# A change to a kernel

A Trainium2 kernel in Tile for eight cores. Each change is traced through the code before it is run; then its result is given, and at the end why.

## The inputs

From the reference program:

~~~python
D_MODEL = 1024
BATCH = 1
SEQ = 2048
DEPTH = 1
DEC_BATCH = 1
DEC_SEQ = 2048
PAST_LEN = 128
HEAD_DIM = 64
N_HEADS = 8
N_KV_HEADS = 2
Q_PER_KV = N_HEADS // N_KV_HEADS
ATTN_WIDTH = N_HEADS * HEAD_DIM
KV_WIDTH = N_KV_HEADS * HEAD_DIM
N_FGROUPS = 8
FGROUP_DIM = 64
F_WIDTH = N_FGROUPS * FGROUP_DIM
MIX_WIDTH = ATTN_WIDTH + F_WIDTH
IN_WIDTH = ATTN_WIDTH + 2 * KV_WIDTH + ATTN_WIDTH + F_WIDTH + F_WIDTH
PLE_DIM = 256
GRID_W = 64
Q_BLOCK = 128
ROPE_THETA = 10000.0
EPS = 1e-6
kernel_name = "hybrid_gqa_fnet_encoder"
_drawn_inputs = setup_float32
def setup_float32(seed: int = 0) -> dict:
    key = jax.random.key(0)
    ks = jax.random.split(key, 16)
    f32 = jnp.float32
    nrm = lambda k, shape, s: jax.random.normal(k, shape, f32) * s
    return {
        "x_prompt": nrm(ks[0], (BATCH, SEQ, D_MODEL), 1.0),
        "x_sample": nrm(ks[1], (DEC_BATCH, DEC_SEQ, D_MODEL), 1.0),
        "p_prompt": nrm(ks[2], (DEPTH, BATCH, SEQ, PLE_DIM), 1.0),
        "p_sample": nrm(ks[3], (DEPTH, DEC_BATCH, DEC_SEQ, PLE_DIM), 1.0),
        "g_norm": 1.0 + nrm(ks[4], (DEPTH, D_MODEL), 0.02),
        "w_in": nrm(ks[5], (DEPTH, D_MODEL, IN_WIDTH), D_MODEL ** -0.5),
        "g_q": 1.0 + nrm(ks[6], (DEPTH, HEAD_DIM), 0.02),
        "g_k": 1.0 + nrm(ks[7], (DEPTH, HEAD_DIM), 0.02),
        "w_fmix": nrm(ks[8], (DEPTH, N_FGROUPS, FGROUP_DIM, FGROUP_DIM), FGROUP_DIM ** -0.5),
        "w_out": nrm(ks[9], (DEPTH, MIX_WIDTH, D_MODEL), MIX_WIDTH ** -0.5),
        "g_ple": 1.0 + nrm(ks[10], (DEPTH, D_MODEL), 0.02),
        "w_ple_gate": nrm(ks[11], (DEPTH, D_MODEL, D_MODEL), D_MODEL ** -0.5),
        "w_ple": nrm(ks[12], (DEPTH, PLE_DIM, D_MODEL), PLE_DIM ** -0.5),
        "g_final": 1.0 + nrm(ks[13], (D_MODEL,), 0.02),
    }
def setup_float32(seed=0):
    import zlib
    import numpy as np
    out = dict(_drawn_inputs(seed))
    spreads = {}
    factors = {'g_norm': 7.738,
     'g_q': 8.0,
     'g_k': 8.0,
     'g_ple': 64.0,
     'g_final': 7.503,
     'p_prompt': 2.987,
     'p_sample': 2.979,
     'w_ple_gate': 4.461,
     'w_ple': 2.982}
    for name, (base, spread) in spreads.items():
        noise = np.random.default_rng([zlib.crc32(name.encode()), seed]).standard_normal(out[name].shape)
        drawn = base * np.exp(spread * noise) if base else spread * noise
        out[name] = __import__('jax').numpy.asarray(drawn.astype(out[name].dtype))
    for name, factor in factors.items():
        out[name] = (out[name] * factor).astype(out[name].dtype)
    return out
def setup_inputs():
    return {k: jnp.asarray(v).astype(jnp.bfloat16) for k, v in setup_float32(0).items()}
~~~

## The kernel

This version passes the check below.

~~~python
import numpy as np
import concourse.bass as bass
import concourse.tile as tile
from concourse import mybir
from concourse.libnrt import (
    TRN2_NUM_CORES_PER_NODE,
    PhysicalAddress,
    get_dma_mask_from_physical,
    logical_to_physical_core_id,
)
F16 = mybir.dt.float16
F32 = mybir.dt.float32
BF16 = mybir.dt.bfloat16
ALU = mybir.AluOpType
ACTF = mybir.ActivationFunctionType
AX = mybir.AxisListType
GROUP = [list(range(8))]
N, D, EPS = 2048, 1024, 1e-6
def input_shard_spec():
    return {}
def _tables():
    rows = N // 64
    inv = 10000.0 ** (-np.arange(16, dtype=np.float64) / 16)
    row = np.repeat(np.arange(rows), 64)[:, None] * inv[None]
    col = np.tile(np.arange(64), rows)[:, None] * inv[None]
    ang = np.concatenate([row, row, col, col], -1)
    cos, sin = np.cos(ang), np.sin(ang)
    sgn = np.where((np.arange(64) // 16) % 2 == 0, -1.0, 1.0)
    sin = sin * sgn
    rope = np.zeros((8, 128, 2, 2, 64), np.float16)
    i = np.arange(128)
    for j in range(8):
        for ab, tok in enumerate((128 * j + i, 1920 - 128 * j + i)):
            rope[j, :, ab, 0] = cos[tok]
            rope[j, :, ab, 1] = sin[tok]
    cs = np.zeros((8, 128, 8, 2, 129), np.float16)
    cx = np.zeros((8, 8, 2, 129), np.float16)
    sc = 1.0 / np.sqrt(N)
    for j in range(8):
        k = 128 * j + np.arange(129)
        for r in range(8):
            n = 128 * r + i
            th = 2 * np.pi * ((n[:, None] * k[None]) % N) / N
            cs[j, :, r, 0] = np.cos(th) * sc
            cs[j, :, r, 1] = np.sin(th) * sc
            th = 2 * np.pi * (((1920 - 128 * r) * k) % N) / N
            cx[j, r, 0] = np.cos(th) * sc
            cx[j, r, 1] = np.sin(th) * sc
    ch = np.zeros((64, 3, 4, 128), np.float16)
    nq = np.zeros((64, 8, 8), np.float16)
    cp = np.arange(64)
    for s in range(4):
        for c in range(32):
            a = 2 * np.pi * ((c * cp) % 64) / 64
            ch[:, 0, s, 32 * s + c] = np.cos(a) / 16
            ch[:, 1, s, 32 * s + c] = np.sin(a) / 16
            ch[:, 2, s, 32 * s + c] = -np.sin(a) / 16
    for g in range(8):
        nq[:, g, g] = np.where(cp % 2 == 0, 1.0, -1.0) / 16
    return rope, cs, cx, ch, nq, np.eye(128, dtype=np.float16)
def _senders():
    node = TRN2_NUM_CORES_PER_NODE
    plans = []
    for parity in (0, 1):
        phys = [logical_to_physical_core_id(lg, parity, trn_type="TRN2") for lg in range(node)]
        plans.append({ps: (lg % 8, phys[lg - lg % 8], get_dma_mask_from_physical(ps, phys[lg - lg % 8])) for lg, ps in enumerate(phys)})
    return plans
def kernel(tc, ins, outs):
    nc = tc.nc
    rope_d, cs_d, cx_d, ch_d, nq_d, id_d = [nc.inline_tensor(t, name=f"tbl{i}") for i, t in enumerate(_tables())]
    xs = [ins["x_prompt"], ins["x_sample"]]
    ps = [ins["p_prompt"], ins["p_sample"]]
    w_in = ins["w_in"][0].rearrange("(a p) c -> p a c", p=128)
    j = nc.sync.partition_id()
    offs = [j * 128, j * (-128) + 1920]
    from contextlib import ExitStack
    es = ExitStack()
    with es:
        P = es.enter_context(tc.tile_pool(name="persist", bufs=1))
        DR = es.enter_context(tc.tile_pool(name="dr", bufs=1, space=bass.MemoryType.DRAM))
        PS = es.enter_context(tc.tile_pool(name="ps", bufs=1, space=bass.MemoryType.PSUM))
        WK = es.enter_context(tc.tile_pool(name="wk", bufs=2))
        st = ExitStack()
        S1 = st.enter_context(tc.tile_pool(name="s1", bufs=1))
        W1 = st.enter_context(tc.tile_pool(name="w1", bufs=2))
        def misc(shape, dt=F32):
            return PS.tile(shape, dt, tag="m", bufs=1, name="m")
        def big(shape, dt=F32):
            return PS.tile(shape, dt, tag="S", bufs=3, name="S")
        us = S1.tile([128, 4, 1024], F16, name="us")
        ue = S1.tile([128, 8, 2, 128], F16, name="ue")
        uo = S1.tile([128, 8, 2, 128], F16, name="uo")
        wf = S1.tile([128, 8, 512], BF16, name="wf")
        wkv = S1.tile([128, 8, 256], BF16, name="wkv")
        wfc = S1.tile([128, 8, 520], F16, name="wfc")
        wq = S1.tile([128, 8, 512], BF16, name="wq")
        uT = S1.tile([128, 8, 512], F16, name="uT")
        wga = S1.tile([128, 8, 512], BF16, name="wga")
        wgf = S1.tile([128, 8, 512], BF16, name="wgf")
        ident = P.tile([128, 128], F16, name="ident")
        nc.scalar.dma_start(out=ident[:], in_=id_d[:, :])
        gn = P.tile([128, 8], BF16, name="gn")
        nc.scalar.dma_start(out=gn[:], in_=ins["g_norm"][0].rearrange("(a p) -> p a", p=128))
        xr = P.tile([128, 4, 1024], BF16, name="xr")
        for s in range(2):
            for ab in range(2):
                nc.sync.dma_start(out=xr[:, s * 2 + ab], in_=xs[s][0, bass.ds(offs[ab], 128), :])
        nc.sync.dma_start(out=wkv[:], in_=w_in[:, :, 512:768])
        rope = S1.tile([128, 2, 2, 64], F16, name="rope")
        nc.sync.dma_start(out=rope[:], in_=rope_d[bass.ds(j, 1)].rearrange("o p a b c -> (o p) a b c"))
        gqk = P.tile([128, 2, 64], BF16, name="gqk")
        nc.scalar.dma_start(out=gqk[:, 0], in_=ins["g_q"][0].partition_broadcast(128))
        nc.scalar.dma_start(out=gqk[:, 1], in_=ins["g_k"][0].partition_broadcast(128))
        nc.sync.dma_start(out=wf[:], in_=w_in[:, :, 1280:1792])
        nc.sync.dma_start(out=wq[:], in_=w_in[:, :, 0:512])
        pT = P.tile([128, 2, 512], BF16, name="pT")
        for s in range(2):
            for ab in range(2):
                b = s * 2 + ab
                nc.sync.dma_start_transpose(out=pT[:, :, b * 128:(b + 1) * 128], in_=ps[s][0, 0, bass.ds(offs[ab], 128), :])
        nc.sync.dma_start(out=wga[:], in_=w_in[:, :, 768:1280])
        gple = P.tile([128, 8], BF16, name="gple")
        wfm = P.tile([64, 8, 64], BF16, name="wfm")
        cht = P.tile([64, 3, 4, 128], F16, name="cht")
        nqt = P.tile([64, 8, 8], F16, name="nqt")
        cst = P.tile([128, 8, 2, 129], F16, name="cst")
        cxt = P.tile([8, 2, 129], F16, name="cxt")
        mhalf = P.tile([128, 16], F32, name="mhalf")
        nc.gpsimd.memset(mhalf[:], -0.5)
        mone = P.tile([128, 16], F32, name="mone")
        nc.gpsimd.memset(mone[:], -1.0)
        kvs = S1.tile([128, 1032], F16, name="kvs")
        kva = P.tile([128, 8, 1032], F16, name="kva")
        gs = S1.tile([128, 2, 520], F16, name="gs")
        gall = P.tile([128, 8, 1040], F16, name="gall")
        vview = kvs[:, 512:1032].rearrange("p (b k c) -> p b k c", b=4, k=2)
        nc.gpsimd.memset(vview[:, :, :, 64:65], 2.0)
        wv = wf[:].rearrange("p a (g c) -> p a g c", g=8)
        cosv = wfc[:, :, 0:256].rearrange("p a (g c) -> p a g c", g=8)
        sinv = wfc[:, :, 264:520].rearrange("p a (g c) -> p a g c", g=8)
        nc.gpsimd.memset(sinv[:, :, :, 0:1], 0.0)
        ones = S1.tile([128, 512], BF16, name="ones")
        nc.vector.memset(ones[:], 0.0)
        gn32 = P.tile([128, 8], F32, name="gn32")
        nc.vector.tensor_copy(out=gn32[:], in_=gn[:])
        qz = P.tile([128, 8, 512], F16, name="qz")
        region = tc.manual_schedule(engines={mybir.EngineType.PE, mybir.EngineType.DVE, mybir.EngineType.Activation, mybir.EngineType.Pool})
        region.__enter__()
        wup = misc([128, 512])
        for _ in range(14):
            nc.tensor.matmul(wup[:], lhsT=ones[:, 0:128], rhs=ones[:], start=True, stop=True)
        ssx = P.tile([128, 4], F32, name="ssx")
        m4 = P.tile([128, 4], F32, name="m4")
        r4 = P.tile([128, 4], F32, name="r4")
        jx = S1.tile([128, 2, 1024], BF16, name="jx")
        def square(b, eng):
            if eng is nc.scalar:
                nc.scalar.activation(out=jx[:, 0], in_=xr[:, b], func=ACTF.Square, accum_out=ssx[:, b:b + 1])
            else:
                nc.vector.scalar_tensor_tensor(out=jx[:, 1], in0=xr[:, b], scalar=1.0, in1=xr[:, b], op0=ALU.mult, op1=ALU.mult, accum_out=ssx[:, b:b + 1])
        def rnorm(s):
            c = slice(2 * s, 2 * s + 2)
            nc.vector.tensor_scalar(out=m4[:, c], in0=ssx[:, c], scalar1=1.0 / D, scalar2=EPS, op0=ALU.mult, op1=ALU.add)
            nc.gpsimd.tensor_tensor(out=r4[:, c], in0=m4[:, c], in1=mhalf[:, 0:2], op=ALU.pow)
        def scale(s):
            for b in (2 * s, 2 * s + 1):
                nc.vector.tensor_scalar(out=us[:, b], in0=xr[:, b], scalar1=r4[:, b:b + 1], scalar2=None, op0=ALU.mult)
        pxs = {}
        def trans(s):
            px = big([128, 8, 2, 128], F16)
            for ab in range(2):
                for a in range(8):
                    nc.tensor.transpose(px[:, a, ab], us[:, 2 * s + ab, a * 128:(a + 1) * 128], ident[:])
            pxs[s] = px
        def evac(s):
            px = pxs[s]
            for a in range(8):
                o, i = uT[:, a, s * 256:(s + 1) * 256], px[:, a].rearrange("p b t -> p (b t)")
                if a >= 4:
                    nc.scalar.activation(out=o, in_=i, func=ACTF.Copy, scale=gn32[:, a:a + 1])
                else:
                    nc.vector.tensor_scalar(out=o, in0=i, scalar1=gn32[:, a:a + 1], scalar2=None, op0=ALU.mult)
        tab = S1.tile([128, 2, 2, 2, 64], F16, name="tab")
        v = lambda a: a.rearrange("p (k h c) -> p k h c", k=2, h=2)
        def tabs(t):
            for ab in range(2):
                nc.vector.tensor_tensor(out=tab[:, t, ab, 0], in0=rope[:, ab, 0], in1=gqk[:, t], op=ALU.mult)
                nc.vector.tensor_tensor(out=v(tab[:, t, ab, 1]), in0=v(rope[:, ab, 1]), in1=v(gqk[:, t])[:, :, ::-1], op=ALU.mult)
        pks = {}
        def kvmm(s):
            pk = big([128, 2, 256])
            for ab in range(2):
                for a in range(8):
                    nc.tensor.matmul(pk[:, ab], lhsT=uT[:, a, s * 256 + ab * 128:s * 256 + ab * 128 + 128], rhs=wkv[:, a], start=a == 0, stop=a == 7)
            pks[s] = pk
        rot = lambda a: a.rearrange("p n (k h c) -> p n k h c", k=2, h=2)[:, :, :, ::-1]
        kst = {}
        def knorm(s):
            pkk = pks[s][:, :, 0:128]
            sq = W1.tile([128, 4, 64], F32, tag="ksq", name="ksq")
            nc.scalar.activation(out=sq[:].rearrange("p (b h) c -> p b (h c)", b=2), in_=pkk, func=ACTF.Square)
            nc.scalar.copy(out=vview[:, 2 * s:2 * s + 2, :, 0:64], in_=pks[s][:, :, 128:256].rearrange("p b (h c) -> p b h c", h=2))
            kr = W1.tile([128, 4, 64], F16, tag="kr", name="kr")
            nc.vector.tensor_copy(out=kr[:].rearrange("p (b h) c -> p b (h c)", b=2), in_=pkk)
            ss = W1.tile([128, 4], F32, tag="kss", name="kss")
            nc.vector.tensor_reduce(out=ss[:], in_=sq[:], axis=AX.X, op=ALU.add)
            nc.vector.tensor_scalar(out=ss[:], in0=ss[:], scalar1=1.0 / 64, scalar2=EPS, op0=ALU.mult, op1=ALU.add)
            rs = W1.tile([128, 4], F32, tag="krs", name="krs")
            nc.gpsimd.tensor_tensor(out=rs[:], in0=ss[:], in1=mhalf[:, 0:4], op=ALU.pow)
            kt1 = W1.tile([128, 4, 64], F16, tag="kt1", name="kt1")
            kt2 = W1.tile([128, 4, 64], F16, tag="kt2", name="kt2")
            for ab in range(2):
                bs = slice(ab * 2, ab * 2 + 2)
                nc.vector.tensor_tensor(out=kt1[:, bs], in0=kr[:, bs], in1=tab[:, 1, ab, 0].unsqueeze(1).to_broadcast([128, 2, 64]), op=ALU.mult)
                nc.vector.tensor_tensor(out=rot(kt2[:, bs])[:, :, :, ::-1], in0=rot(kr[:, bs]), in1=v(tab[:, 1, ab, 1]).unsqueeze(1).to_broadcast([128, 2, 2, 2, 16]), op=ALU.mult)
            nc.vector.tensor_tensor(out=kt1[:], in0=kt1[:], in1=kt2[:], op=ALU.add)
            kst[s] = kt1, rs
        def kfin(s):
            kt1, rs = kst[s]
            kn = W1.tile([128, 4, 64], F16, tag="kn", name="kn")
            nc.vector.tensor_tensor(out=kn[:], in0=kt1[:], in1=rs[:].unsqueeze(2).to_broadcast([128, 4, 64]), op=ALU.mult)
            pt = misc([128, 2, 128], F16)
            for b in range(2):
                nc.tensor.transpose(pt[:, b], kn[:, b * 2:b * 2 + 2].rearrange("p h c -> p (h c)"), ident[:])
            nc.vector.tensor_copy(out=kvs[:, s * 256:s * 256 + 256].rearrange("p (b t) -> p b t", b=2), in_=pt[:])
        def fold_w(aa, e):
            for a in aa:
                e.tensor_tensor(out=cosv[:, a, :, 1:32], in0=wv[:, a, :, 1:32], in1=wv[:, a, :, 63:32:-1], op=ALU.add)
                e.tensor_tensor(out=sinv[:, a, :, 1:32], in0=wv[:, a, :, 1:32], in1=wv[:, a, :, 63:32:-1], op=ALU.subtract)
        def fold_u(s):
            A = uT[:, :, s * 256:s * 256 + 128]
            B = uT[:, :, s * 256 + 128:s * 256 + 256]
            nc.vector.tensor_tensor(out=ue[:, :, s, 1:128], in0=A[:, :, 1:128], in1=B[:, :, 127:0:-1], op=ALU.add)
            nc.vector.tensor_tensor(out=uo[:, :, s, 1:128], in0=A[:, :, 1:128], in1=B[:, :, 127:0:-1], op=ALU.subtract)
            nc.vector.tensor_copy(out=ue[:, :, s, 0:1], in_=A[:, :, 0:1])
            nc.vector.tensor_copy(out=uo[:, :, s, 0:1], in_=A[:, :, 0:1])
        def gmm(s):
            pg = big([128, 2, 512])
            for t, (u_, lo, n_) in enumerate(((ue, 0, 264), (uo, 264, 256))):
                for a in range(8):
                    nc.tensor.matmul(pg[:, t, 0:n_], lhsT=u_[:, a, s], rhs=wfc[:, a, lo:lo + n_], start=a == 0, stop=a == 7)
                nc.scalar.copy(out=gs[:, s, lo:lo + n_], in_=pg[:, t, 0:n_])
        gx = S1.tile([2, 520], F16, name="gx")
        def gxmm():
            px = big([2, 2, 512])
            for t, (lo, n_) in enumerate(((0, 264), (264, 256))):
                for a in range(8):
                    nc.tensor.matmul(px[:, t, 0:n_], lhsT=uT[:, a, 128::256], rhs=wfc[:, a, lo:lo + n_], start=a == 0, stop=a == 7)
                c = nc.scalar.copy(out=gx[:, lo:lo + n_], in_=px[:, t, 0:n_])
            return c
        def q(b, pq):
            for a in range(8):
                nc.tensor.matmul(pq[:], lhsT=uT[:, a, b * 128:(b + 1) * 128], rhs=wq[:, a], start=a == 0, stop=a == 7)
                if a % 2:
                    yield 526
            qr = W1.tile([128, 8, 64], F16, tag="qr", name="qr")
            qsq = W1.tile([128, 8, 64], F32, tag="qsq", bufs=1, name="qsq")
            nc.scalar.activation(out=qsq[:], in_=pq[:].rearrange("p (h c) -> p h c", h=8), func=ACTF.Square)
            nc.scalar.copy(out=qr[:], in_=pq[:].rearrange("p (h c) -> p h c", h=8))
            qss = W1.tile([128, 8], F32, tag="qss", name="qss")
            nc.vector.tensor_reduce(out=qss[:], in_=qsq[:], axis=AX.X, op=ALU.add)
            nc.vector.tensor_scalar(out=qss[:], in0=qss[:], scalar1=64 * EPS, scalar2=None, op0=ALU.add)
            qrs = W1.tile([128, 8], F32, tag="qrs", name="qrs")
            nc.gpsimd.tensor_tensor(out=qrs[:], in0=qss[:], in1=mhalf[:, 0:8], op=ALU.pow)
            qt1 = W1.tile([128, 8, 64], F16, tag="qt1", name="qt1")
            qt2 = W1.tile([128, 8, 64], F16, tag="qt2", name="qt2")
            nc.vector.tensor_tensor(out=qt1[:], in0=qr[:], in1=tab[:, 0, b % 2, 0].unsqueeze(1).to_broadcast([128, 8, 64]), op=ALU.mult)
            nc.vector.tensor_tensor(out=rot(qt2[:])[:, :, :, ::-1], in0=rot(qr[:]), in1=v(tab[:, 0, b % 2, 1]).unsqueeze(1).to_broadcast([128, 8, 2, 2, 16]), op=ALU.mult)
            nc.vector.tensor_tensor(out=qt1[:], in0=qt1[:], in1=qt2[:], op=ALU.add)
            yield 1400
            qn = W1.tile([128, 4, 2, 64], F16, tag="qn", name="qn")
            for kv in range(2):
                nc.vector.tensor_tensor(out=qn[:, :, kv], in0=qt1[:, kv * 4:kv * 4 + 4], in1=qrs[:, kv * 4:kv * 4 + 4].unsqueeze(2).to_broadcast([128, 4, 64]), op=ALU.mult)
            pt = misc([128, 4, 128], F16)
            for p in range(4):
                nc.tensor.transpose(pt[:, p], qn[:, p].rearrange("p h c -> p (h c)"), ident[:])
            for kv in range(2):
                nc.vector.tensor_copy(out=qz[kv * 64:kv * 64 + 64, kv * 4:kv * 4 + 4, b * 128:(b + 1) * 128], in_=pt[kv * 64:kv * 64 + 64])
            yield 280
        def run(gen):
            for _ in gen:
                pass
        square(0, nc.scalar)
        square(1, nc.vector)
        rnorm(0)
        square(2, nc.scalar)
        square(3, nc.vector)
        scale(0)
        trans(0)
        rnorm(1)
        tabs(1)
        scale(1)
        evac(0)
        trans(1)
        kvmm(0)
        nc.gpsimd.memset(qz[64:128, 0:4], 0.0)
        evac(1)
        kvmm(1)
        knorm(0)
        fold_u(0)
        kfin(0)
        knorm(1)
        fold_w((0, 1), nc.vector)
        fold_w((4, 5, 6), nc.gpsimd)
        kfin(1)
        fold_w((2, 3, 7), nc.vector)
        nc.vector.tensor_copy(out=cosv[:, :, :, 0], in_=wv[:, :, :, 0])
        nc.vector.tensor_copy(out=wfc[:, :, 256:264], in_=wv[:, :, :, 32])
        fold_u(1)
        nc.gpsimd.memset(qz[0:64, 4:8], 0.0)
        gxd = DR.tile([8, 2, 520], F16, name="gxd")
        with tc.collective(replica_groups=GROUP, shared_outs=[kva[:], gall[:], gxd[:]], sems=3) as cc:
            i0 = cc.remote_dma_broadcast_einops(kva[:], kvs[:], remote_sem=cc.sems[0], repeat="R p f -> S p R f")
            gmm(0)
            gmm(1)
            lastc = gxmm()
            tabs(0)
            i1 = cc.remote_dma_broadcast_einops(gall[:], gs[:].rearrange("p s c -> p (s c)"), remote_sem=cc.sems[1], repeat="R p f -> S p R f")
            i2 = cc.remote_dma_broadcast_einops(gxd[:], gx[:], remote_sem=cc.sems[2], repeat="R p f -> S R p f")
            with tc.issue_after(lastc.ins):
                nc.scalar.dma_start(out=wgf[:], in_=w_in[:, :, 1792:2304])
                nc.scalar.dma_start(out=wfm[:], in_=ins["w_fmix"][0].rearrange("g c d -> c g d"))
                nc.scalar.dma_start(out=cht[:], in_=ch_d[:, :, :, :])
                nc.scalar.dma_start(out=nqt[:], in_=nq_d[:, :, :])
                nc.scalar.dma_start(out=gple[:], in_=ins["g_ple"][0].rearrange("(a p) -> p a", p=128))
            cc.wait_inc(cc.sems[0], i0, acquire=[kva[:]])
            cc.wait_inc(cc.sems[1], i1, acquire=[gall[:]])
            cc.wait_inc(cc.sems[2], i2, acquire=[gxd[:]])
        gxa = P.tile([8, 2, 520], F16, name="gxa")
        nc.sync.dma_start(out=gxa[:], in_=gxd[:])
        nc.sync.dma_start(out=cst[:], in_=cs_d[bass.ds(j, 1)].rearrange("o p r t k -> (o p) r t k"))
        nc.sync.dma_start(out=cxt[:], in_=cx_d[bass.ds(j, 1)].rearrange("o r t k -> (o r) t k"))
        qs = []
        for b in range(4):
            g_ = q(b, big([128, 512]))
            for _ in range(5):
                next(g_)
            qs.append(g_)
            if b:
                run(qs[b - 1])
        run(qs[3])
        gas = P.tile([128, 4, 512], F16, name="gas")
        gfs = P.tile([128, 4, 512], F16, name="gfs")
        def silu2(pp, dst):
            th = WK.tile([128, 512], F16, tag="th", name="th")
            nc.scalar.activation(out=th[:], in_=pp[:], func=ACTF.Tanh, scale=0.5)
            nc.vector.scalar_tensor_tensor(out=dst, in0=th[:], scalar=1.0, in1=pp[:], op0=ALU.add, op1=ALU.mult)
        def ga(b):
            pp = misc([128, 512])
            for a in range(8):
                nc.tensor.matmul(pp[:], lhsT=uT[:, a, b * 128:(b + 1) * 128], rhs=wga[:, a], start=a == 0, stop=a == 7)
                if a % 2:
                    yield 526
            silu2(pp, gas[:, b])
        def gf(g):
            pp = misc([128, 512])
            for a in range(8):
                nc.tensor.matmul(pp[:], lhsT=wgf[:, a, g * 128:(g + 1) * 128], rhs=uT[:, a], start=a == 0, stop=a == 7)
                if a % 2:
                    yield 526
            silu2(pp, gfs[:, g])
        wc = P.tile([128, 3, 4, 128], F16, name="wc")
        wn = P.tile([8, 4, 128], F16, name="wn")
        mixT = P.tile([128, 8, 512], F16, name="mixT")
        def fprep():
            for t in range(3):
                pw = misc([128, 8, 64])
                for g in range(8):
                    nc.tensor.matmul(pw[:, g], lhsT=cht[:, t, g % 4], rhs=wfm[:, g], start=True, stop=True)
                nc.scalar.copy(out=wc[:, t], in_=pw[:].rearrange("p (a g) c -> p a (g c)", a=4))
                yield 300
            pw = misc([8, 8, 64])
            for g in range(8):
                nc.tensor.matmul(pw[:, g], lhsT=nqt[:, g], rhs=wfm[:, g], start=True, stop=True)
            nc.scalar.copy(out=wn[:], in_=pw[:].rearrange("p (a g) c -> p a (g c)", a=4))
            yield 300
        def dft(s):
            ut = WK.tile([128, 5, 129], F16, tag="ut", name="ut")
            for m, (lo, n_, cs_) in enumerate(((0, 128, 0), (128, 128, 0), (256, 8, 0), (264, 128, 1), (392, 128, 1))):
                pu = misc([128, 129])
                for r in range(8):
                    nc.tensor.matmul(pu[0:n_], lhsT=gall[:, r, s * 520 + lo:s * 520 + lo + n_], rhs=cst[:, r, cs_], start=r == 0, stop=False)
                nc.tensor.matmul(pu[0:n_], lhsT=gxa[:, s, lo:lo + n_], rhs=cxt[:, cs_], start=False, stop=True)
                nc.scalar.copy(out=ut[0:n_, m], in_=pu[0:n_])
                yield 620
            for g in range(4):
                pm = misc([128, 256])
                for ab in range(2):
                    kk = slice(0, 128) if ab == 0 else slice(128, 0, -1)
                    o = pm[:, ab * 128:(ab + 1) * 128]
                    nc.tensor.matmul(o, lhsT=wc[:, 0, g], rhs=ut[:, g // 2, kk], start=True, stop=False)
                    nc.tensor.matmul(o, lhsT=wc[:, 2 - ab, g], rhs=ut[:, 3 + g // 2, kk], start=False, stop=False)
                    nc.tensor.matmul(o, lhsT=wn[:, g], rhs=ut[0:8, 2, kk], start=False, stop=True)
                nc.vector.tensor_tensor(out=mixT[:, 4 + g, s * 256:(s + 1) * 256], in0=pm[:], in1=gfs[:, g, s * 256:(s + 1) * 256], op=ALU.mult)
                yield 420
        negm = P.tile([128, 4, 8, 2], F32, name="negm")
        heads = [0, 4, 1, 5, 2, 6, 3, 7]
        groups = [heads[0:2], heads[2:3], heads[3:5], heads[5:6], heads[6:8]]
        ats = {}
        def combine(b, gi, O):
            grp = groups[gi]
            nh = len(grp)
            i0 = heads.index(grp[0])
            at = ats[b]
            Ob = WK.tile([128, nh, 2, 65], F32, tag=f"Ob{nh}", name="Ob")
            nc.scalar.copy(out=Ob[:], in_=O)
            w = WK.tile([128, nh, 4], F32, tag=f"w{nh}", name="w")
            nc.scalar.activation(out=w[:, :, 1], in_=wd[:, b, i0:i0 + nh], func=ACTF.Exp)
            nc.gpsimd.tensor_tensor(out=Ob[:, :, 0], in0=Ob[:, :, 0], in1=w[:, :, 1:2].to_broadcast([128, nh, 65]), op=ALU.mult)
            nc.gpsimd.tensor_tensor(out=Ob[:, :, 0], in0=Ob[:, :, 0], in1=Ob[:, :, 1], op=ALU.add)
            nc.gpsimd.tensor_tensor(out=w[:, :, 2], in0=Ob[:, :, 0, 64], in1=mone[:, 0:nh], op=ALU.pow)
            nc.gpsimd.tensor_tensor(out=Ob[:, :, 1, 0:64], in0=Ob[:, :, 0, 0:64], in1=w[:, :, 2:3].to_broadcast([128, nh, 64]), op=ALU.mult)
            for hi, h in enumerate(grp):
                nc.gpsimd.tensor_tensor(out=at[:, h * 64:(h + 1) * 64], in0=Ob[:, hi, 1, 0:64], in1=gas[:, b, h * 64:(h + 1) * 64], op=ALU.mult)
        def mixt(b):
            pt = misc([128, 4, 128], F16)
            for i in range(4):
                nc.tensor.transpose(pt[:, i], ats[b][:, i * 128:(i + 1) * 128], ident[:])
            nc.vector.tensor_copy(out=mixT[:, 0:4, b * 128:(b + 1) * 128], in_=pt[:])
            yield 280
        wd = P.tile([128, 4, 8], F32, name="wd")
        Oall = PS.tile([128, 3, 2, 65], F32, tag="O", bufs=1, name="O")
        units = [(b, gi, hi, h, hf) for b in range(4) for gi, grp in enumerate(groups) for hi, h in enumerate(grp) for hf in range(2)]
        Os = {}
        prts = {}
        pend = []
        LAG = 5
        F2 = {}
        def qk(u):
            b, gi, hi, h, hf = units[u]
            s = b // 2
            i = heads.index(h)
            S = big([128, 1024])
            for c in range(2):
                r0 = hf * 4 + c * 2
                nc.tensor.matmul(S[:, c * 512:(c + 1) * 512].rearrange("p (r t) -> p r t", r=2), lhsT=qz[:, h, b * 128:(b + 1) * 128], rhs=kva[:, r0:r0 + 2, s * 256:(s + 1) * 256], start=True, stop=True)
            nm = negm[:, b, i, hf:hf + 1]
            nc.vector.tensor_reduce(out=nm, in_=S[:], axis=AX.X, op=ALU.max, negate=True)
            if hf == 1:
                nc.vector.tensor_tensor(out=nm, in0=nm, in1=negm[:, b, i, 0:1], op=ALU.min)
                nc.gpsimd.tensor_tensor(out=wd[:, b, i:i + 1], in0=nm, in1=negm[:, b, i, 0:1], op=ALU.subtract)
            pr = WK.tile([128, 1024], F16, tag="pr", bufs=4, name="pr")
            nc.scalar.activation(out=pr[:], in_=S[:], func=ACTF.Exp, bias=nm, scale=1.0)
            prT = WK.tile([128, 8, 128], F16, tag="prT", bufs=5, name="prT")
            nc.sync.dma_start_transpose(out=prT[:], in_=pr[:])
            prts[u] = prT
        def pv(u):
            b, gi, hi, h, hf = units[u]
            s, kv = b // 2, h // 4
            nh = len(groups[gi])
            if hi == 0 and hf == 0:
                if gi == 0:
                    ats[b] = WK.tile([128, 512], F16, tag="at", name="at")
                Os[b, gi] = Oall[:, 0:2] if nh == 2 else Oall[:, 2:3]
            O = Os[b, gi]
            prT = prts.pop(u)
            for t in range(8):
                r, t2 = hf * 4 + t // 2, t % 2
                v0 = 512 + (s * 2 + t2) * 130 + kv * 65
                nc.tensor.matmul(O[:, hi, hf], lhsT=prT[:, t], rhs=kva[:, r, v0:v0 + 65], start=t == 0, stop=t == 7)
            if hi == nh - 1 and hf == 1:
                combine(b, gi, O)
                if gi == len(groups) - 1:
                    pend.append((u + LAG + 4, mixt(b)))
        def load2():
            st.close()
            S2 = es.enter_context(tc.tile_pool(name="s2", bufs=1, reuse_waits="tile"))
            F2["W"] = es.enter_context(tc.tile_pool(name="w2", bufs=2, reuse_waits="tile"))
            wo = F2["wo"] = S2.tile([128, 8, 1024], BF16, name="wo")
            nc.sync.dma_start(out=wo[:], in_=ins["w_out"][0].rearrange("(a p) c -> p a c", p=128))
            wg = F2["wg"] = S2.tile([128, 8, 1024], BF16, name="wg")
            nc.sync.dma_start(out=wg[:], in_=ins["w_ple_gate"][0].rearrange("(a p) c -> p a c", p=128))
            wple = F2["wple"] = S2.tile([128, 2, 1024], BF16, name="wple")
            nc.sync.dma_start(out=wple[:], in_=ins["w_ple"][0].rearrange("(a p) c -> p a c", p=128))
            gfin = F2["gfin"] = S2.tile([128, 1024], BF16, name="gfin")
            nc.sync.dma_start(out=gfin[:], in_=ins["g_final"][:].partition_broadcast(128))
            F2["pl"] = S2.tile([128, 4, 1024], F16, name="pl")
            F2["yb"] = S2.tile([128, 4, 1024], BF16, name="yb")
            return
            yield
        halves = [slice(0, 512), slice(512, 1024)]
        def ple(b):
            for hs in halves:
                pp = misc([128, 512])
                for a in range(2):
                    nc.tensor.matmul(pp[:], lhsT=pT[:, a, b * 128:(b + 1) * 128], rhs=F2["wple"][:, a, hs], start=a == 0, stop=a == 1)
                nc.scalar.activation(out=F2["pl"][:, b, hs], in_=pp[:], func=ACTF.Copy, scale=0.5)
                yield 526
        def rstd(ss, c, tag):
            v_ = F2["W"].tile([128, 1], F32, tag=tag + "v", name="rv")
            nc.gpsimd.tensor_scalar(out=v_[:], in0=ss[:], scalar1=c * 4096.0 / D, scalar2=c * EPS, op0=ALU.mult, op1=ALU.add)
            r_ = F2["W"].tile([128, 1], F32, tag=tag + "r", name="rr")
            nc.gpsimd.tensor_tensor(out=r_[:], in0=v_[:], in1=mhalf[:, 0:1], op=ALU.pow)
            return r_
        hts, r1s = {}, {}
        def half_psum(late):
            if late:
                ph = big([128, 1024])
                return [ph[:, hs] for hs in halves]
            return [None, None]
        def outp(b, late):
            W2, wo = F2["W"], F2["wo"]
            tk = slice(b * 128, (b + 1) * 128)
            h = W2.tile([128, 1024], F16, tag="h", bufs=3, name="h")
            ss = W2.tile([128, 1], F32, tag="hss", name="hss")
            phs = half_psum(late)
            for i, hs in enumerate(halves):
                o = phs[i] if late else misc([128, 512])[:]
                for n_, a in enumerate((4, 5, 6, 7, 0, 1, 2, 3)):
                    nc.tensor.matmul(o, lhsT=mixT[:, a, tk], rhs=wo[:, a, hs], start=a == 4, stop=a == 3)
                    if n_ % 2:
                        yield 526
                nc.vector.tensor_tensor(out=h[:, hs], in0=o, in1=xr[:, b, hs], op=ALU.add)
            jk = W2.tile([128, 1024], BF16, tag="jk", bufs=1, name="jk")
            nc.scalar.activation(out=jk[:], in_=h[:], func=ACTF.Square, scale=1.0 / 64, accum_out=ss[:])
            r1s[b] = rstd(ss, 4.0, "a")
            hts[b] = h
        def gate(b, late):
            W2, wg, pl, yb = F2["W"], F2["wg"], F2["pl"], F2["yb"]
            h = hts[b]
            hT = W2.tile([128, 8, 128], F16, tag="hT", name="hT")
            for i4 in range(2):
                pt = misc([128, 4, 128], F16)
                for i in range(4):
                    nc.tensor.transpose(pt[:, i], h[:, (i4 * 4 + i) * 128:(i4 * 4 + i + 1) * 128], ident[:])
                nc.vector.tensor_tensor(out=hT[:, i4 * 4:i4 * 4 + 4], in0=pt[:], in1=gple[:, i4 * 4:i4 * 4 + 4].unsqueeze(2).to_broadcast([128, 4, 128]), op=ALU.mult)
                yield 500
            y = W2.tile([128, 1024], F16, tag="y", name="y")
            th = W2.tile([128, 1024], F16, tag="gt", name="gt")
            phs = half_psum(late)
            for q_, hs in enumerate(halves):
                o = phs[q_] if late else misc([128, 512])[:]
                for a in range(8):
                    nc.tensor.matmul(o, lhsT=hT[:, a], rhs=wg[:, a, hs], start=a == 0, stop=a == 7)
                    if a % 2:
                        yield 526
                nc.scalar.activation(out=th[:, hs], in_=o, func=ACTF.Tanh, scale=r1s[b][:])
                nc.vector.scalar_tensor_tensor(out=y[:, hs], in0=th[:, hs], scalar=1.0, in1=pl[:, b, hs], op0=ALU.add, op1=ALU.mult)
                nc.vector.tensor_tensor(out=y[:, hs], in0=y[:, hs], in1=h[:, hs], op=ALU.add)
            jk = W2.tile([128, 1024], BF16, tag="jk", bufs=1, name="jk")
            ss2 = W2.tile([128, 1], F32, tag="yss", name="yss")
            nc.scalar.activation(out=jk[:], in_=y[:], func=ACTF.Square, scale=1.0 / 64, accum_out=ss2[:])
            r2 = rstd(ss2, 1.0, "b")
            nc.vector.scalar_tensor_tensor(out=yb[:, b], in0=y[:], scalar=r2[:], in1=F2["gfin"][:], op0=ALU.mult, op1=ALU.mult)
        queue = [q(2, big([128, 512]))] if False else []
        queue += [q(b, None) for b in ()]
        queue += [ga(b) for b in range(4)] + [gf(g) for g in range(4)] + [load2(), fprep(), dft(0), dft(1)] + [ple(b) for b in range(4)]
        credit, cur = 4000, None
        for u in range(64 + LAG):
            if u < 64:
                qk(u)
            if u >= LAG:
                pv(u - LAG)
            if u:
                credit = min(credit, 2000) + 480
            while credit > 0:
                if cur is None:
                    due = [p for p in pend if p[0] <= u]
                    if due:
                        pend.remove(due[0])
                        cur = due[0][1]
                    elif queue:
                        cur = queue.pop(0)
                        if isinstance(cur, tuple):
                            cur = q(cur[1], misc([128, 512]))
                    else:
                        break
                c = next(cur, None)
                if c is None:
                    cur = None
                else:
                    credit -= c
        for g_ in ([cur] if cur else []) + queue + [p[1] for p in pend]:
            run(g_)
        outs_order = [outp(0, True), outp(1, True), gate(0, True), outp(2, True), gate(1, True), outp(3, True), gate(2, True), gate(3, True)]
        for g_ in outs_order:
            run(g_)
        region.__exit__(None, None, None)
        yb = F2["yb"]
        recv = DR.tile([4, 8, 128, 1024], BF16, name="recv")
        plans = _senders()
        node = TRN2_NUM_CORES_PER_NODE
        alike = plans[0] == plans[1]
        jj = nc.sync.partition_id()
        with tc.collective(replica_groups=GROUP, shared_outs=[recv[:]], sems=4) as cc:
            for b in range(4):
                for arm in tc.SwitchCoreId([mybir.EngineType.Pool], n=node if alike else 4 * node):
                    pl_ = plans[arm.node_id_4 & 1]
                    rank, dst, mask = pl_[arm.pa.phys]
                    if rank == 0:
                        total = sum(bin(m_).count("1") for r_, d_, m_ in pl_.values() if d_ == arm.pa.phys and r_ != 0)
                        if b == 0:
                            cc.wait_entry_barrier(synchronizes=[recv[:]])
                        cc.wait_inc(cc.sems[b], total, acquire=[recv[b]])
                    else:
                        pa = PhysicalAddress.from_phys(dst)
                        cc.remote_dma(recv[b, rank], yb[:, b], remote_sem=cc.sems[b], pid=pa.pnc, routing_id=pa.rid, dma_engine_mask=mask)
                s, ab = b // 2, b % 2
                r0 = 0 if ab == 0 else 1920
                nc.scalar.dma_start(out=outs[s][0, r0:r0 + 128, :], in_=yb[:, b])
                with tc.If(jj == 0):
                    for r in range(1, 8):
                        r0 = 128 * r if ab == 0 else 1920 - 128 * r
                        nc.sync.dma_start(out=outs[s][0, r0:r0 + 128, :], in_=recv[b, r])
~~~

## The check

Each version is built for the chip and then run in the instruction-level simulator with its race detector on. The run must end, and the outputs must be finite and agree with the reference within bounds. A version can fail by a data race, a semaphore race, a deadlock, NaN or inf, wrong values, a read of memory that it has not written, or a refusal by the build. The simulator fills memory that was never written with NaN and refuses most reads of bytes that still belong to an earlier tile. Tile gives a tile its slot at its first write; tiles of one tag take their slots in the order in which the code first writes them, while other ready work may be reordered; a deadlock over slots is found when the kernel is built.

## Change 1, to the kernel above

~~~diff
--- before.py
+++ after.py
@@ -195,13 +195,15 @@
             pks[s] = pk
         rot = lambda a: a.rearrange("p n (k h c) -> p n k h c", k=2, h=2)[:, :, :, ::-1]
         kst = {}
+        def kcopy(s):
+            kr = W1.tile([128, 4, 64], F16, tag="kr", name="kr")
+            nc.scalar.copy(out=kr[:].rearrange("p (b h) c -> p b (h c)", b=2), in_=pks[s][:, :, 0:128])
+            nc.scalar.copy(out=vview[:, 2 * s:2 * s + 2, :, 0:64], in_=pks[s][:, :, 128:256].rearrange("p b (h c) -> p b h c", h=2))
+            kst[s] = kr
         def knorm(s):
-            pkk = pks[s][:, :, 0:128]
-            sq = W1.tile([128, 4, 64], F32, tag="ksq", name="ksq")
-            nc.scalar.activation(out=sq[:].rearrange("p (b h) c -> p b (h c)", b=2), in_=pkk, func=ACTF.Square)
-            nc.scalar.copy(out=vview[:, 2 * s:2 * s + 2, :, 0:64], in_=pks[s][:, :, 128:256].rearrange("p b (h c) -> p b h c", h=2))
-            kr = W1.tile([128, 4, 64], F16, tag="kr", name="kr")
-            nc.vector.tensor_copy(out=kr[:].rearrange("p (b h) c -> p b (h c)", b=2), in_=pkk)
+            kr = kst[s]
+            sq = W1.tile([128, 4, 64], BF16, tag="ksq", name="ksq")
+            nc.vector.tensor_tensor(out=sq[:], in0=kr[:], in1=kr[:], op=ALU.mult)
             ss = W1.tile([128, 4], F32, tag="kss", name="kss")
             nc.vector.tensor_reduce(out=ss[:], in_=sq[:], axis=AX.X, op=ALU.add)
             nc.vector.tensor_scalar(out=ss[:], in0=ss[:], scalar1=1.0 / 64, scalar2=EPS, op0=ALU.mult, op1=ALU.add)
@@ -253,6 +255,7 @@
                 nc.tensor.matmul(pq[:], lhsT=uT[:, a, b * 128:(b + 1) * 128], rhs=wq[:, a], start=a == 0, stop=a == 7)
                 if a % 2:
                     yield 526
+            yield None
             qr = W1.tile([128, 8, 64], F16, tag="qr", name="qr")
             qsq = W1.tile([128, 8, 64], F32, tag="qsq", bufs=1, name="qsq")
             nc.scalar.activation(out=qsq[:], in_=pq[:].rearrange("p (h c) -> p h c", h=8), func=ACTF.Square)
@@ -267,7 +270,7 @@
             nc.vector.tensor_tensor(out=qt1[:], in0=qr[:], in1=tab[:, 0, b % 2, 0].unsqueeze(1).to_broadcast([128, 8, 64]), op=ALU.mult)
             nc.vector.tensor_tensor(out=rot(qt2[:])[:, :, :, ::-1], in0=rot(qr[:]), in1=v(tab[:, 0, b % 2, 1]).unsqueeze(1).to_broadcast([128, 8, 2, 2, 16]), op=ALU.mult)
             nc.vector.tensor_tensor(out=qt1[:], in0=qt1[:], in1=qt2[:], op=ALU.add)
-            yield 1400
+            yield None
             qn = W1.tile([128, 4, 2, 64], F16, tag="qn", name="qn")
             for kv in range(2):
                 nc.vector.tensor_tensor(out=qn[:, :, kv], in0=qt1[:, kv * 4:kv * 4 + 4], in1=qrs[:, kv * 4:kv * 4 + 4].unsqueeze(2).to_broadcast([128, 4, 64]), op=ALU.mult)
@@ -293,30 +296,42 @@
         evac(0)
         trans(1)
         kvmm(0)
-        nc.gpsimd.memset(qz[64:128, 0:4], 0.0)
+        tabs(0)
         evac(1)
         kvmm(1)
+        kcopy(0)
+        kcopy(1)
+        fold_w((4, 5), nc.gpsimd)
+        fold_w((0, 1, 2), nc.vector)
         knorm(0)
-        fold_u(0)
+        fold_w((3,), nc.vector)
+        knorm(1)
+        q0 = q(0, big([128, 512]))
+        for _ in range(5):
+            next(q0)
+        q1 = q(1, big([128, 512]))
+        for _ in range(5):
+            next(q1)
         kfin(0)
-        knorm(1)
-        fold_w((0, 1), nc.vector)
-        fold_w((4, 5, 6), nc.gpsimd)
         kfin(1)
-        fold_w((2, 3, 7), nc.vector)
+        fold_w((6,), nc.gpsimd)
         nc.vector.tensor_copy(out=cosv[:, :, :, 0], in_=wv[:, :, :, 0])
         nc.vector.tensor_copy(out=wfc[:, :, 256:264], in_=wv[:, :, :, 32])
+        fold_w((7,), nc.vector)
+        fold_u(0)
         fold_u(1)
-        nc.gpsimd.memset(qz[0:64, 4:8], 0.0)
         gxd = DR.tile([8, 2, 520], F16, name="gxd")
         with tc.collective(replica_groups=GROUP, shared_outs=[kva[:], gall[:], gxd[:]], sems=3) as cc:
             i0 = cc.remote_dma_broadcast_einops(kva[:], kvs[:], remote_sem=cc.sems[0], repeat="R p f -> S p R f")
             gmm(0)
             gmm(1)
+            i1 = cc.remote_dma_broadcast_einops(gall[:], gs[:].rearrange("p s c -> p (s c)"), remote_sem=cc.sems[1], repeat="R p f -> S p R f")
             lastc = gxmm()
-            tabs(0)
-            i1 = cc.remote_dma_broadcast_einops(gall[:], gs[:].rearrange("p s c -> p (s c)"), remote_sem=cc.sems[1], repeat="R p f -> S p R f")
             i2 = cc.remote_dma_broadcast_einops(gxd[:], gx[:], remote_sem=cc.sems[2], repeat="R p f -> S R p f")
+            nc.gpsimd.memset(qz[64:128, 0:4], 0.0)
+            nc.gpsimd.memset(qz[0:64, 4:8], 0.0)
+            run(q0)
+            run(q1)
             with tc.issue_after(lastc.ins):
                 nc.scalar.dma_start(out=wgf[:], in_=w_in[:, :, 1792:2304])
                 nc.scalar.dma_start(out=wfm[:], in_=ins["w_fmix"][0].rearrange("g c d -> c g d"))
@@ -330,15 +345,6 @@
         nc.sync.dma_start(out=gxa[:], in_=gxd[:])
         nc.sync.dma_start(out=cst[:], in_=cs_d[bass.ds(j, 1)].rearrange("o p r t k -> (o p) r t k"))
         nc.sync.dma_start(out=cxt[:], in_=cx_d[bass.ds(j, 1)].rearrange("o r t k -> (o r) t k"))
-        qs = []
-        for b in range(4):
-            g_ = q(b, big([128, 512]))
-            for _ in range(5):
-                next(g_)
-            qs.append(g_)
-            if b:
-                run(qs[b - 1])
-        run(qs[3])
         gas = P.tile([128, 4, 512], F16, name="gas")
         gfs = P.tile([128, 4, 512], F16, name="gfs")
         def silu2(pp, dst):
@@ -426,6 +432,7 @@
         pend = []
         LAG = 5
         F2 = {}
+        Ss = {}
         def qk(u):
             b, gi, hi, h, hf = units[u]
             s = b // 2
@@ -439,6 +446,9 @@
             if hf == 1:
                 nc.vector.tensor_tensor(out=nm, in0=nm, in1=negm[:, b, i, 0:1], op=ALU.min)
                 nc.gpsimd.tensor_tensor(out=wd[:, b, i:i + 1], in0=nm, in1=negm[:, b, i, 0:1], op=ALU.subtract)
+            Ss[u] = S, nm
+        def ex(u):
+            S, nm = Ss.pop(u)
             pr = WK.tile([128, 1024], F16, tag="pr", bufs=4, name="pr")
             nc.scalar.activation(out=pr[:], in_=S[:], func=ACTF.Exp, bias=nm, scale=1.0)
             prT = WK.tile([128, 8, 128], F16, tag="prT", bufs=5, name="prT")
@@ -542,17 +552,17 @@
             nc.scalar.activation(out=jk[:], in_=y[:], func=ACTF.Square, scale=1.0 / 64, accum_out=ss2[:])
             r2 = rstd(ss2, 1.0, "b")
             nc.vector.scalar_tensor_tensor(out=yb[:, b], in0=y[:], scalar=r2[:], in1=F2["gfin"][:], op0=ALU.mult, op1=ALU.mult)
-        queue = [q(2, big([128, 512]))] if False else []
-        queue += [q(b, None) for b in ()]
-        queue += [ga(b) for b in range(4)] + [gf(g) for g in range(4)] + [load2(), fprep(), dft(0), dft(1)] + [ple(b) for b in range(4)]
-        credit, cur = 4000, None
+        DONE = object()
+        queue = [ga(0), ga(1), ("q", 2), ga(2), ("q", 3), ga(3)] + [gf(g) for g in range(4)] + [load2(), fprep(), dft(0), dft(1)] + [ple(b) for b in range(4)]
+        credit, cur = 0, None
         for u in range(64 + LAG):
             if u < 64:
                 qk(u)
+            if 1 <= u <= 64:
+                ex(u - 1)
             if u >= LAG:
                 pv(u - LAG)
-            if u:
-                credit = min(credit, 2000) + 480
+            credit = 2200 if u < 4 else min(credit, 600) + 560
             while credit > 0:
                 if cur is None:
                     due = [p for p in pend if p[0] <= u]
@@ -565,11 +575,16 @@
                             cur = q(cur[1], misc([128, 512]))
                     else:
                         break
-                c = next(cur, None)
-                if c is None:
+                c = next(cur, DONE)
+                if c is DONE:
                     cur = None
+                    if u >= 4:
+                        break
+                elif c is None:
+                    break
                 else:
                     credit -= c
+        print("left", len(queue))
         for g_ in ([cur] if cur else []) + queue + [p[1] for p in pend]:
             run(g_)
         outs_order = [outp(0, True), outp(1, True), gate(0, True), outp(2, True), gate(1, True), outp(3, True), gate(2, True), gate(3, True)]
~~~

### Trace

1. The diff, hunk by hunk.
 - `kcopy(s)` is new: ACT copies `pks[s]` into `kr` (W1, bufs 2) and into `vview`. `knorm` takes `kr` from `kst[s]` and squares it on DVE into a BF16 `ksq`.
 - `q` gains `yield None` after its matmuls, and `yield 1400` becomes `yield None`.
 - The prologue moves `tabs(0)`, adds q0 and q1 with `big` (tag S, 3 slots of 2 banks), reorders `fold_w`, `kfin` and `fold_u`, and moves the `qz` memsets and `run(q0)`, `run(q1)` into the collective. `i1` moves before `gxmm()`.
 - The four-trip `qs` loop goes. q(2) and q(3) enter the queue as tuples on `misc` (tag m, 1 slot).
 - `qk` is split, with Exp and the transpose in `ex(u)`. Credits change, DONE is a sentinel, and a print is added.

2. `kcopy`/`knorm`. `kcopy(0)` and `kcopy(1)` fill both `kr` slots. `kr = kst[s]` reads before `kst[s] = kt1, rs` rebinds the key, and `kfin(s)` follows both. `vview[:, 2*s:2*s+2, :, 0:64]` is still written for s = 0 and 1, and column 64 comes from the earlier memset. The ACT copies read PSUM and write SBUF, which ScalarE may do. The new `tensor_tensor` has F16 SBUF inputs that start in the same quadrant.

3. Does BF16 `sq` trip a low-precision check or spoil values? The reduction writes `ss`, which is F32, so the accumulation output is full width. The Trainium skill's VectorE page gives FP32 internal compute. One rounding per square is about 2^-9 relative at most. Over 64 unbiased terms the sum moves by roughly 2e-4, and the -0.5 power halves that to about 1e-4. Scores may reach a few hundred because `g_q` and `g_k` are each scaled by 8, so a score may move by a few hundredths. The F16 rounding of `kn` and `qn`, already there, is of similar size. This is a small residual risk, since the bound is not printed.

4. Five `next` calls on q0. The matmuls yield at a = 1, 3, 5, 7, and the fifth call reaches `yield None`. Only matmuls are therefore issued before the collective; `pq` is read later, in `run(q0)`. Does holding two S slots make a cycle?
 - px0, px1, pk0 take slots 0, 1, 2. pk1 takes slot 0 after `evac(0)`.
 - pq0 takes slot 1 after `evac(1)`. pq1 takes slot 2 once `kcopy(0)` has finished; `knorm` no longer reads PSUM, so nothing later holds pk0.
 - gmm(0) takes slot 0 after `kcopy(1)`.
 - gmm(1) finds slots 1 and 2 held by pq0 and pq1, whose readers come later on ACT. A fixed rotation would give it slot 1 and deadlock.
 Tile takes slots from a free pool at first write. pg0's only readers are `nc.scalar.copy(out=gs[:, s, lo:lo + n_] ...)` for s = 0, and they precede gmm(1)'s copies on ACT. Slot 0 is released without needing q0. gxmm reuses it the same way after gmm(1). No cycle forms under that rule.

5. Tag m in the prologue: wup, pt of kfin(0), pt of kfin(1), pt of q0, pt of q1. Each is written after the previous one's last access. `qsq` (bufs 1) in q1 waits for q0's `tensor_reduce`, which was issued earlier. `kt1`, `kt2` and `krs` have two slots for two live `knorm` calls. Closed.

6. Fold coverage. The groups (4,5), (0,1,2), (3), (6), (7) cover all eight values of a. The lines for `cosv[..., 0]` and `wfc[:, :, 256:264]` remain, and the zeros in `sinv[..., 0:1]` are set earlier. Both `fold_u` calls precede both `gmm` calls. `tabs(0)` reads `rope` and `gqk`, loaded above, and writes `tab[:, 0]` before any `q` tail.

7. `qz`. The memsets zero [64:128, heads 0:4] and [0:64, heads 4:8]. `run(q0)` writes [0:64, 0:4] and [64:128, 4:8], the complementary halves. Zeroing is for all 512 columns, ahead of every `qk`. On Pool the memsets sit behind the sends, if Pool issues those; the sends need `kvs`, `gs` and `gx`, which do not need `qz`. No wait runs back.

8. Collective. `i1` sends `gs` after gmm(0) and gmm(1), which fill all 520 columns for both s. `i2` still follows `gxmm`. Each send keeps its own semaphore, and the three `wait_inc` calls keep the pairing i0/0, i1/1, i2/2. The ACT DMAs keep an edge from `lastc`, an earlier ACT instruction. They now also follow the ACT work of q0 and q1, which depends on none of their data.

9. Are q(2) and q(3) finished before their reads at u = 32 and u = 48, and before load2 closes W1? Credits by hand:
 - u=0: 2200; ga(0) takes 4×526, leaving 96, then finishes; ga(1) takes one yield, leaving -430.
 - u=1: three more yields finish ga(1); q(2) takes two.
 - u=2: two more, then None, break. u=3: tail part, None, break.
 - u=4: 600+560 = 1160; the 280 yield, then DONE, break. q(2) is complete at u=4.
 - u=5 to 7: ga(2). u=8: 736, q(3) takes two; u=9 and 10 one each; u=11 and 12 the Nones; u=13 complete.
 - u=14 to 16: ga(3). u=17 to 32: the four gf with mixt(0) at u=25.
 - u=33: load2. u=34–35 fprep; u=36–43 dft(0); u=44 mixt(1); u=45–52 dft(1); then ple up to about u=60, with mixt(2) at u=57.
 q(3) at 13 is ahead of 48, and W1 closes at 33. No tuple is left for the tail loop, which would call `run` on it.

10. `gas` reads: the first combine of b = 0, 1, 2, 3 comes at loop u = 8, 24, 40, 56. The ga finish at u = 0, 1, 7, 16. `at` has two slots: b=2 needs one at u=37 after mixt(0) at 25, and b=3 at u=53 after mixt(1) at 44.

11. Tag m in the loop. q(2) holds its pq over u=1 to 3. No `qk`, `ex` or `pv` takes tag m, and a due mixt starts only when `cur is None`. Its pt comes after the reads of pq by Square and copy. Closed.

12. `ex`. Iteration u issues qk(u) then ex(u-1). S(u) needs the slot of S(u-3), whose Exp was issued in iteration u-2. At the start the slots come from pg, pq0 and pq1, all read already. prT(u-1) needs the release of prT(u-6), done by `pv(u-6)` in iteration u-1. `pv(u-5)` pops a prT made by ex(u-5) in iteration u-4. u=64 runs ex(63), and pv(63) runs at u=68. `nm` travels in `Ss`, so for hf=1 it is the min-updated column and for hf=0 its own, as combine expects.

13. Weighing. No fault was found. The riskiest new access is gmm(1)'s first write while pq0 and pq1 are held. It closes by the free-pool rule and the `gs` copies that release pg0. If slots rotated strictly, the build would find a deadlock. Second is the BF16 square. The forecast is a pass.

Verdict before the run: it passes the check (chance of passing: 82 in 100).

### Result

The version passed the check.

## Why change 1 passed

A near version read memory that it had not written, or went out of bounds:

~~~text
concourse.bass_interp.WorkerFailure: Worker process crashed during simulation: 1 (exit code 1), 2 (exit code 1), 3 (exit code 1), 4 (exit code 1), 5 (exit code 1), 6 (exit code 1), 7 (exit code 1), 8 (exit code 1)
Worker 1 raised RuntimeError: Attempt to read data for sbuf tensor gas_477 (id: 65) accessed memory that's uninitialized
(The other workers' errors are in this exception's `raised`, and on stderr.)
~~~

From that version to this one (the hunks that bear on the fault; 2 others are left out):

~~~diff
--- before.py
+++ after.py
@@ -271,5 +271,5 @@
             nc.vector.tensor_tensor(out=rot(qt2[:])[:, :, :, ::-1], in0=rot(qr[:]), in1=v(tab[:, 0, b % 2, 1]).unsqueeze(1).to_broadcast([128, 8, 2, 2, 16]), op=ALU.mult)
             nc.vector.tensor_tensor(out=qt1[:], in0=qt1[:], in1=qt2[:], op=ALU.add)
-            yield 1400
+            yield None
             qn = W1.tile([128, 4, 2, 64], F16, tag="qn", name="qn")
             for kv in range(2):
@@ -310,4 +310,7 @@
         for _ in range(5):
             next(q0)
+        q1 = q(1, big([128, 512]))
+        for _ in range(5):
+            next(q1)
         kfin(0)
         kfin(1)
@@ -329,4 +332,5 @@
             nc.gpsimd.memset(qz[0:64, 4:8], 0.0)
             run(q0)
+            run(q1)
             with tc.issue_after(lastc.ins):
                 nc.scalar.dma_start(out=wgf[:], in_=w_in[:, :, 1792:2304])
@@ -549,8 +553,7 @@
             r2 = rstd(ss2, 1.0, "b")
             nc.vector.scalar_tensor_tensor(out=yb[:, b], in0=y[:], scalar=r2[:], in1=F2["gfin"][:], op0=ALU.mult, op1=ALU.mult)
-        queue = [q(2, big([128, 512]))] if False else []
-        queue += [q(b, None) for b in ()]
-        queue += [("q", 1), ga(0), ("q", 2), ("q", 3)] + [ga(b) for b in range(1, 4)] + [gf(g) for g in range(4)] + [load2(), fprep(), dft(0), dft(1)] + [ple(b) for b in range(4)]
-        credit, cur = 4000, None
+        DONE = object()
+        queue = [ga(0), ga(1), ("q", 2), ga(2), ("q", 3), ga(3)] + [gf(g) for g in range(4)] + [load2(), fprep(), dft(0), dft(1)] + [ple(b) for b in range(4)]
+        credit, cur = 0, None
         for u in range(64 + LAG):
             if u < 64:
@@ -560,5 +563,5 @@
             if u >= LAG:
                 pv(u - LAG)
-            credit = min(credit, 4000 if u < 4 else 1200) + 480
+            credit = 2200 if u < 4 else min(credit, 600) + 560
             while credit > 0:
                 if cur is None:
~~~

`combine` reads `gas[:, b, h * 64:(h + 1) * 64]`, and only `silu2(pp, gas[:, b])` at the end of `ga(b)` writes it. The writer must be traced first. For b = 0, 1, 2, 3 the first `combine` comes at u = 8, 24, 40, 56, ahead of that trip's credit loop.

Here `queue = [ga(0), ga(1), ("q", 2), ga(2), ("q", 3), ga(3)]` with `credit = 2200 if u < 4 else min(credit, 600) + 560` ends the four `ga` at u = 0, 1, 7, 16.

The near version queued `("q", 1), ga(0), ("q", 2), ("q", 3)` ahead of `ga(1)`, refilled 480 a trip and charged 1400 for each q tail. By hand, with the yield after q's matmuls taken as free (the near version's line is not printed), its q(2) ends at u = 11, q(3) at 19, and `ga(1)` makes its last matmul yield at u = 22, leaving credit -520; u = 23 reaches only -40. `silu2` is traced in the loop of u = 24, just after that trip's `pv(19)` called `combine(1, 0, ...)`. That fits "sbuf tensor gas_477 ... uninitialized"; the message names no slice, but by the same count only `gas[:, 1]` is late: `ga(0)` ends at u = 3, and `ga(2)` and `ga(3)` end well before u = 40 and 56. Moving q(1) before the loop, the free tail and `ga(1)` in second place remove it. The deciding rule comes from the code's trace order plus the checker's ban on unwritten reads.

On a chip. No chip run of this version is shown, and a pass in the simulator leaves that open.

The trace in hindsight. The forecast was right. Step 10 decided it: its finishes 0, 1, 7, 16 and reads 8, 24, 40, 56 recount correctly, as do step 9's credits.

Step 10, "b=2 needs one at u=37" and "b=3 at u=53": those are the `WK.tile` calls; the slot is taken at `combine`'s first write, u = 40 and 56. Its conclusion stands.

Step 12, "the slots come from pg, pq0 and pq1": by step 4 the third slot's last holder is `gxmm`'s px.

Steps 4 and 13 rested on an assumed free pool; the pass excludes the deadlock feared for gmm(1). Step 3's "about 2^-9 relative at most" is false: BF16 keeps 8 significant bits, so one rounding can reach 2^-8, and the estimates of 2e-4 and 1e-4 should be about twice as large. The pass settles step 3's doubt for these inputs. Step 13 ranked gmm(1) riskiest; the near failure lay in the `gas` timing.

To carry over. When a kernel traces background generators on a credit budget, recount the trip in which each producer's last line is traced and compare it with the consumer's first read, including which comes first inside the same trip.
